# A change to a kernel

A Trainium2 kernel in raw Bass. Each change is traced through the code before it is run; then its result is given, and at the end why.

## The inputs

From the reference program:

~~~python
D_MODEL = 1024
BATCH = 1
SEQ = 512
DEPTH = 1
CHUNK = 64
D_MIX = D_MODEL
D_GMLP = D_MIX // 2
GMLP_GROUPS = 4
GMLP_GROUP_DIM = D_GMLP // GMLP_GROUPS
GMLP_BLOCK = 128
D_SB = D_MIX - D_GMLP
SB_HEADS = 8
SB_HEAD_DIM = D_SB // SB_HEADS
SB_QBLOCK = 128
N_EXPERTS = 64
TOP_K = 8
N_GROUPS = 8
TOPK_GROUPS = 4
D_EXPERT = D_MODEL // 4
D_SHARED = D_EXPERT
ROUTED_SCALE = 2.5
EPS = 1e-6
D_IN = 2 * D_GMLP + 3 * D_SB
kernel_name = 'hybrid_gmlp_stickbreak_moe_block'
_drawn_inputs = setup_inputs
def setup_inputs(seed: int = 0) -> dict:
    key = jax.random.key(seed)
    ks = jax.random.split(key, 24)
    n = lambda k, shape, s: jax.random.normal(k, shape, jnp.float32) * s
    L, D, E, F = DEPTH, D_MODEL, N_EXPERTS, D_EXPERT
    return {
        'x': n(ks[0], (BATCH, SEQ, D), 1.0),
        'c': n(ks[1], (BATCH, D), 1.0),
        'w_ada': n(ks[2], (L, D, 6 * D), 0.5 * D ** -0.5),
        'b_ada': n(ks[3], (L, 6 * D), 0.02),
        'g_pre_mix': 1.0 + n(ks[4], (L, D), 0.02),
        'w_in': n(ks[5], (L, D, D_IN), D ** -0.5),
        'ln_sgu_g': 1.0 + n(ks[6], (L, D_GMLP), 0.02),
        'ln_sgu_b': n(ks[7], (L, D_GMLP), 0.02),
        'w_spatial': n(ks[8], (L, GMLP_GROUPS, GMLP_BLOCK, GMLP_BLOCK), GMLP_BLOCK ** -0.5),
        'b_spatial': 1.0 + n(ks[9], (L, GMLP_GROUPS, GMLP_BLOCK), 0.1),
        'g_branch': 1.0 + n(ks[10], (L, D_MIX), 0.02),
        'w_out': n(ks[11], (L, D_MIX, D), D_MIX ** -0.5),
        'g_post_mix': 1.0 + n(ks[12], (L, D), 0.02),
        'g_pre_ffn': 1.0 + n(ks[13], (L, D), 0.02),
        'w_router': n(ks[14], (L, D, E), D ** -0.5),
        'router_bias': n(ks[15], (L, E), 0.01),
        'w_gate': n(ks[16], (L, E, D, F), D ** -0.5),
        'w_up': n(ks[17], (L, E, D, F), D ** -0.5),
        'w_down': n(ks[18], (L, E, F, D), F ** -0.5),
        'ws_gate': n(ks[19], (L, D, D_SHARED), D ** -0.5),
        'ws_up': n(ks[20], (L, D, D_SHARED), D ** -0.5),
        'ws_down': n(ks[21], (L, D_SHARED, D), D_SHARED ** -0.5),
        'g_post_ffn': 1.0 + n(ks[22], (L, D), 0.02),
    }
def setup_inputs(seed=0):
    import zlib
    import numpy as np
    out = dict(_drawn_inputs(seed))
    spreads = {}
    factors = {'g_pre_mix': 3.143,
     'ln_sgu_g': 6.824,
     'ln_sgu_b': 7.047,
     'g_branch': 4.027,
     'g_post_mix': 3.784,
     'g_post_ffn': 8.0}
    for name, (base, spread) in spreads.items():
        noise = np.random.default_rng([zlib.crc32(name.encode()), seed]).standard_normal(out[name].shape)
        drawn = base * np.exp(spread * noise) if base else spread * noise
        out[name] = __import__('jax').numpy.asarray(drawn.astype(out[name].dtype))
    for name, factor in factors.items():
        out[name] = (out[name] * factor).astype(out[name].dtype)
    return out
~~~

## The kernel

This version passes the check below. Parts that the changes do not touch are left out, as marked.

~~~python
from contextlib import ExitStack
import concourse.bass as bass
from concourse import mybir
F32 = mybir.dt.float32
F32R = mybir.dt.float32r
BF16 = mybir.dt.bfloat16
I32 = mybir.dt.int32
U32 = mybir.dt.uint32
ALU = mybir.AluOpType
ACT = mybir.ActivationFunctionType
AX_X = mybir.AxisListType.X
P = 128
D = 1024
T = 512
TT = T // P
KD = D // P
KH = KD // 2
WO_RING = 3
DG = 512
GROUPS = 4
HEADS = 8
HD = 64
CHUNK = 64
E = 64
TOPK = 8
EG = 8
EPG = E // EG
TOPG = 4
F = 256
KF = F // P
SCALE_ROUTED = 2.5
EPS = 1e-6
NEG = -1.0e30
CAP = 40.0
BANK = 512
OVER = TOPK * T // P
COLS = E + OVER + 2
VC = 6
BIG_ROW = 1 << 17
POOL_K = 2
def block_kernel(nc, x, c, w_ada, b_ada, g_pre_mix, w_in, ln_sgu_g, ln_sgu_b, w_spatial, b_spatial,
                 g_branch, w_out, g_post_mix, g_pre_ffn, w_router, router_bias, w_gate, w_up,
                 w_down, ws_gate, ws_up, ws_down, g_post_ffn, out):
    with ExitStack() as ctx:
        def sem(name):
            return ctx.enter_context(nc.semaphore(name))
        base = 16512
        def at(name, shape, dt, off):
            return nc.alloc_sbuf_tensor_at(name, shape, dt, offset=base + off)
        KB = 1024
        raw = at("raw", [P, 2, 3, 2048], F32, 0)
        whi = at("whi", [P, 2, 3, 2048], F32R, 48 * KB)
        wlo = at("wlo", [P, 2, 3, 2048], F32R, 96 * KB)
        yall = at("yall", [P, TT, 9, D], F32, 0)
        ada = [at("ada0", [P, 2, D], F32, 0), at("ada1", [P, 2, D], F32, 8 * KB),
# ... lines 56 to 88 left out
        hg = at("hg", [P, KD, P], F32, 160 * KB)
        hthi = at("hthi", [P, KD, P], F32R, 164 * KB)
        htlo = at("htlo", [P, KD, P], F32R, 168 * KB)
        ysb = at("ysb", [P, D], F32, 172 * KB)
# ... lines 93 to 106 left out
        smalls = [small0]
        def small(name, shape, dt):
            n = 1
            for s in shape[1:]:
                n *= s
            n *= 2 if dt == BF16 else 4
            t = at(name, shape, dt, smalls[0])
            smalls[0] += -(-n // 32) * 32
            return t
# ... lines 116 to 130 left out
        act_s = small("act_s", [P, KF, P], F32)
        acthi = at("acthi", [P, KF, P], F32R, 184 * KB)
        actlo = at("actlo", [P, KF, P], F32R, 185 * KB)
        sht = at("sht", [P, 2, KF, P], F32, 136 * KB)
        ysh = [at("ysh0", [P, D], F32, 140 * KB), at("ysh1", [P, D], F32, 172 * KB)]
        c_col = small("c_col", [P, KD], F32)
        sc_col = small("sc_col", [P, KD], F32)
        a1c = small("a1c", [P, KD], F32)
        b1c = small("b1c", [P, KD], F32)
        bsc = small("bsc", [P, KD], F32)
        bsh = small("bsh", [P, KD], F32)
        gpm = small("gpm", [P, KD], F32)
        gb = small("gb", [P, KD], F32)
        bsp = small("bsp", [P, GROUPS], F32)
        rb = small("rb", [P, E], F32)
        wr = at("wr", [P, KD, E], F32, 190 * KB)
        stat = small("stat", [P, 6, TT], F32)
        var = small("var", [P, 6, TT], F32)
        root = small("root", [P, 6, TT], F32)
        rs = small("rs", [P, 6, TT], F32)
        nt = small("nt", [P, TT], F32)
        ss16 = small("ss16", [P, TT, 4], F32)
        top2 = at("top2", [P, TT, EG, 8], F32, 186 * KB)
        gs = small("gs", [P, TT, EG], F32)
        gcmp = at("gcmp", [P, TT, EG, EG], F32, 187 * KB)
        gcmp2 = at("gcmp2", [P, TT, EG, EG], F32, 188 * KB)
        gtri = at("gtri", [P, EG, EG], F32, 193 * KB + 512)
        gm = small("gm", [P, TT, EG], F32)
        top8 = small("top8", [P, TT, 8], F32)
        wsum = small("wsum", [P, TT], F32)
        ext = small("ext", [E, 2], F32)
        extb = small("extb", [E, 1], BF16)
        iot32 = small("iot32", [E, OVER], F32)
        iote = small("iote", [E, 1], F32)
        tmp32 = small("tmp32", [E, OVER], F32)
        selx = small("selx", [E, OVER], F32)
        jm = small("jm", [E, OVER], F32)
        nover = small("nover", [1, 1], I32)
        eid = small("eid", [1, OVER], I32)
        offs = small("offs", [P, OVER], F32)
        pair = small("pair", [P, 2], F32)
        inval = small("inval", [P, 1], F32)
        desti = small("desti", [P, 1], I32)
# ... lines 174 to 179 left out
        ps = ctx.enter_context(nc.psum_tensor("ps", [P, 8 * BANK], F32))
        def bank(b, n=1):
            return ps[:, b * BANK:(b + n) * BANK]
        h_rows = nc.dram_tensor("h_rows", [T, D], F32, kind="Internal").ap()
        y_rows = nc.dram_tensor("y_rows", [9 * T, D], F32, kind="Internal").ap()
# ... lines 185 to 253 left out
        sact_ok = sem("sact_ok")
        sat_tr = sem("sat_tr")
        sat_ev = sem("sat_ev")
        sdn_mm = sem("sdn_mm")
        sdn_ev = sem("sdn_ev")
# ... lines 259 to 278 left out
        gathered = sem("gathered")
        ht_tr = sem("ht_tr")
        hthi_ok = sem("hthi_ok")
        htlo_ok = sem("htlo_ok")
        gu_mm = sem("gu_mm")
# ... lines 284 to 294 left out
        ypool_ok = sem("ypool_ok")
        ysum_ok = sem("ysum_ok")
        out_ok = sem("out_ok")
        out_done = sem("out_done")
        ada_v = w_ada.rearrange("(p k) n -> p k n", k=KD)
        win_v = w_in.rearrange("(p k) n -> p k n", k=KD)
        wo_v = w_out.rearrange("(k p) n -> p k n", p=P)
        wg_v = w_gate.rearrange("e (p k) f -> e p (k f)", k=KD)
        wu_v = w_up.rearrange("e (p k) f -> e p (k f)", k=KD)
        wd_v = w_down.rearrange("e (p k) n -> e p (k n)", k=KF)
        y_v = y_rows.rearrange("(r t p) n -> t p r n", r=9, p=P)
        SC1, SH1, GA1, SC2, SH2, GA2 = 1, 0, 2, 4, 3, 5
        def ada_slot(n):
            slots = [m % 3 if m < 9 else m % 2 for m in range(n + 1)]
            same = [m for m in range(n + 1) if slots[m] == slots[n]]
            return slots[n], len(same), same[-2] if len(same) > 1 else None
        CHUNKS = [SC1, SH1, GA1, SC2, SH2, GA2]
        COLG = [DG, 0, 2 * DG, 2 * DG + 512, 2 * DG + 1024]
        PIECES = 2 * len(COLG)
        H1_BANK = [0, 1, 2, 3, 4, 5, 6, 4]
        H2_BANK = [6, 2, 0, 4]
        SH_BANK = [3, 1, 3, 3]
        ZOFF = {3: 0, 2: 512, 0: 896, 1: 1024}
        ZW = {t: P * (t + 1) for t in range(TT)}
        AOFF = {j: ZOFF[TT - 1 - j] for j in range(TT)}
        AW = {j: T - P * j for j in range(TT)}
        ST_X, ST_VS, ST_V, ST_G, ST_S, ST_O = range(6)
        def part(tile, slot, piece, c0, c1):
            if tile is whi:
                piece = (1, 2, 0)[piece]
            if isinstance(slot, int):
                return tile[:, slot, piece, c0:c1]
            return tile[:, bass.ds(slot, 1), piece, c0:c1].rearrange("p s f -> p (s f)")
        def pair_out(ac, A, ct):
            ac.wait_ge(o_mm, 2 * ct + 2)
            if ct >= 1:
                ac.wait_ge(ss_mm, ct)
            A(sq[:, :], bank(6), ACT.Square)
            A(mixhi[1][:, ct, :], bank(6), ACT.Copy, scale=gb[:, 4 + ct:5 + ct]).then_inc(o_ev, 1)
        block = ctx.enter_context(nc.Block())
        @block.sync
        def _(sp):
            sp.dma_start(c_col[:, :], c.rearrange("(p k) -> p k", k=KD)).then_inc(c_in, 16)
# ... lines 338 to 360 left out
            def load_piece(e, slot, sems, p_):
                sp.dma_start(raw[:, slot, p_, :], (wg_v, wu_v, wd_v)[p_][bass.ds(e, 1)].rearrange("e p f -> p (e f)"))\
                  .then_inc(sems[p_], 16)
            def load(e, slot, sems, before):
                for p_ in range(3):
                    before(p_)
                    load_piece(e, slot, sems, p_)
            def freed(n):
                sp.wait_ge(lo_dve, n)
                sp.wait_ge(lo_pool, n)
# ... lines 371 to 413 left out
            def then(ins):
                step[0] += 1
                ins.then_inc(pool_step, 1)
                gp.wait_ge(pool_step, step[0])
            last_row, last_routed = gp.to_reg(T - 1), gp.to_reg(TOPK * T - 1)
            def pick(tile, op, fill, pattern, mult, base_=0):
                return gp.affine_select(out=tile, in_=tile, compare_op=op, fill=fill, base=base_,
                                        pattern=pattern, channel_multiplier=mult)
# ... lines 422 to 477 left out
            def gather(b):
                gp.wait_ge(idx_ok, b + 1)
                gp.sem_inc(gather_go, 1)
                gp.indirect_dma_start(out=hg[:, :, :].rearrange("p k q -> p (k q)"), out_offset=None,
                                      in_=h_rows, in_offset=bass.IndirectOffsetOnAxis(ap=idxg[:, 0:1], axis=0),
                                      bounds_check=last_row, oob_is_err=False).then_inc(gathered, 16)
            def scatter(b):
                gp.wait_ge(y_ok, b + 1)
                gp.wait_ge(idxs_ok, b + 1)
                gp.sem_inc(scatter_go, 1)
                gp.indirect_dma_start(out=y_rows, out_offset=bass.IndirectOffsetOnAxis(ap=idxs[:, 0:1], axis=0),
                                      in_=ysb[:, :], in_offset=None,
                                      bounds_check=last_routed, oob_is_err=False).then_inc(scattered, 16)
            def low_raw(b, wslot, rslot, piece):
                gp.wait_ge(hi_ok, b * 3 + (piece + 1))
                c0 = 2048 - POOL_K * 256
                gp.tensor_tensor(part(wlo, wslot, piece, c0, 2048), raw[:, rslot, piece, c0:2048],
                                 part(whi, wslot, piece, c0, 2048).bitcast(F32), ALU.subtract)\
                  .then_inc(lo_pool, 1)
            def one(b, wslot, rslot, first):
                low_raw(b, wslot, rslot, 0)
                low_raw(b, wslot, rslot, 1)
                gather(b + 1)
                low_raw(b, wslot, rslot, 2)
                if first != 0 and first != 1:
                    scatter(b - 2)
# ... lines 504 to 543 left out
        def _(ac):
            A = nc.scalar.activation
            step = [0]
            def then(ins):
                step[0] += 1
                ins.then_inc(a_step, 1)
                ac.wait_ge(a_step, step[0])
            def load(dst, src):
                ac.dma_start(dst, src).then_inc(vec_in, 16)
            def load_row(dst, src):
                ac.dma_start(dst, src).then_inc(row_in, 16)
# ... lines 555 to 564 left out
            def take_root(st, c0=0, c1=TT):
                roots[0] += 1
                ac.wait_ge(var_ok, roots[0])
                A(root[:, st, c0:c1], var[:, st, c0:c1], ACT.Sqrt).then_inc(root_ok, 1)
            for t in range(TT):
                ac.wait_ge(x_in[t], 16)
                ins = A(junk[:, :], xs[:, t, :], ACT.Square, accum_out=stat[:, ST_X, t:t + 1])
                ins.then_inc(sumsq, 1) if t == TT - 1 else then(ins)
            take_root(ST_X)
            ac.wait_ge(rs_x_ok, 1)
            for t in range(TT):
                A(z1[:, t].rearrange("p k q -> p q k"), xs[:, t, :].rearrange("p (q k) -> p q k", k=KD),
                  ACT.Copy, scale=rs[:, ST_X, t:t + 1]).then_inc(z_ok, 1)
            def piece_high(i):
                ac.wait_ge(win_in[i % 2], 16 * (i // 2 + 1))
                if i >= 2:
                    ac.wait_ge(proj_mm, 4 * (i - 1))
                A(wphi[:, i % 2], wraw[:, i % 2], ACT.Copy).then_inc(wphi_ok, 1)
            ac.wait_ge(ab_ok, 1)
            for k in range(KD):
# ... lines 585 to 591 left out
            def evacuate(g):
                for m in range(4):
# ... lines 594 to 599 left out
                    elif g == 2:
                        ins = A(qt[:, m, :], src, ACT.Copy, scale=HD ** -0.5)
                    elif g == 3:
                        ins = A(kt[:, m, :], src, ACT.Copy)
                    else:
                        ins = A(vv[:, m, :], src, ACT.Copy)
                    ins.then_inc(proj_ev, 1)
            def gated_out(k):
                ac.wait_ge(og_tr, k + 1)
                A(mixhi[0][:, k, :], bank(4 + k % 2), ACT.Copy, scale=gb[:, k:k + 1]).then_inc(og_ev, 1)
            piece_high(1)
            piece_high(2)
# ... lines 612 to 624 left out
            for t in range(TT):
                ins = A(junk[:, 0:DG], v_sb[:, t, :], ACT.Square, accum_out=stat[:, ST_V, t:t + 1])
                ins.then_inc(sumsq, 1) if t == TT - 1 else then(ins)
            take_root(ST_V)
            evacuate(1)
# ... lines 630 to 640 left out
            for t in range(TT):
                ins = A(junk[:, 0:DG], u_sb[:, t, :], ACT.Square, accum_out=stat[:, ST_G, t:t + 1])
                ins.then_inc(sumsq, 1) if t == TT - 1 else then(ins)
            ac.wait_ge(sumsq, 3)
            evacuate(4)
            take_root(ST_G)
            for h in range(HEADS + 1):
# ... lines 648 to 653 left out
                if h >= 1:
                    g = h - 1
                    ac.wait_ge(att_tr, g + 1)
                    if g >= 2:
                        ac.wait_ge(o_mm, g - 1)
                    A(at_sb[:, g % 2, :], ps[:, 3 * BANK:3 * BANK + 1280], ACT.Copy).then_inc(a_ok, 1)
                if h < HEADS:
                    for n in (2 * h, 2 * h + 1):
                        ac.wait_ge(wo_in[n % WO_RING], 16 * (n // WO_RING + 1))
                        A(wohi[:, n // 2, (n % 2) * 512:(n % 2 + 1) * 512], woraw[:, n % WO_RING], ACT.Copy)\
                            .then_inc(wohi_ok, 1)
                if h >= 3 and h % 2 == 1:
                    pair_out(ac, A, (h - 3) // 2)
            pair_out(ac, A, 3)
            take_root(ST_X)
            def shared_silu(t):
                ac.wait_ge(sgu_mm, t + 1)
                if t >= 1:
                    ac.wait_ge(sact_ok, t)
                A(sg[:, :], bank(SH_BANK[t])[:, 0:F], ACT.Silu).then_inc(ssg_ok, 1)
            def shared_evac(t):
                ac.wait_ge(sat_tr, t + 1)
                if t >= 2:
                    ac.wait_ge(sdn_mm, t - 1)
                A(sht[:, t % 2], bank(6)[:, 0:F].rearrange("p (k q) -> p k q", k=KF), ACT.Copy)\
                    .then_inc(sat_ev, 1)
            def shared_rows(t):
                ac.wait_ge(sdn_mm, t + 1)
                if t >= 2:
                    ac.wait_ge(ysh_out[t % 2], 16)
                A(ysh[t % 2][:, :], bank(4, 2), ACT.Copy).then_inc(sdn_ev, 1)
            def high(b, wslot, rslot, piece, landed):
                ac.wait_ge(*landed)
                A(part(whi, wslot, piece, 0, 2048), raw[:, rslot, piece, :], ACT.Copy).then_inc(hi_ok, 1)
            def branch_g(t):
                ac.wait_ge(wo_mm, t + 1)
                if t == 0:
                    ac.wait_ge(rs_g_ok, 1)
                    ac.wait_ge(rs_sb_ok, 1)
                if t >= 2:
                    ac.wait_ge(h2_ok, t - 1)
                b0 = (t % 2) * 4
                A(o_sb[:, t % 2, :], bank(b0, 2), ACT.Copy, scale=rs[:, ST_G, t:t + 1]).then_inc(wo_a, 1)
            def squares_s(t):
                ac.wait_ge(wo_o, t + 1)
                A(junk[:, :], o_sb[:, t % 2, :], ACT.Square, accum_out=stat[:, ST_S, t:t + 1]).then_inc(sumsq, 1)
            def squares_o(t):
                ac.wait_ge(wo_x, t + 1)
                A(junk[:, :], xs[:, t, :], ACT.Square, accum_out=stat[:, ST_O, t:t + 1]).then_inc(sumsq, 1)
            def rows_out(t):
                ac.wait_ge(h2_tr, t + 1)
                A(h2t[:, :, t * P:(t + 1) * P], bank(H2_BANK[t], 2).rearrange("p (k q) -> p k q", k=KD), ACT.Copy)\
                    .then_inc(h2_ev, 1)
            def silu(b):
                ac.wait_ge(gu_mm, b + 1)
                A(sg[:, :], bank(2)[:, 0:F], ACT.Silu).then_inc(silu_ok, 1)
            def ht_high(b):
                ac.wait_ge(ht_tr, b + 1)
                A(hthi[:, :, :], bank(0, 2).rearrange("p (k q) -> p k q", k=KD), ACT.Copy).then_inc(hthi_ok, 1)
            for t in range(TT):
                branch_g(t)
# ... lines 715 to 717 left out
                    take_root(ST_O, t - 1, t)
                squares_s(t)
                take_root(ST_S, t, t + 1)
                if t == TT - 1:
                    rows_out(2)
                squares_o(t)
            take_root(ST_O, TT - 1, TT)
            shared_silu(0)
            high(0, 0, 0, 0, (w_in_sem[0][0], 16))
            rows_out(TT - 1)
            ac.wait_ge(lg_mm, 1)
            A(scores[:, :, :], ps[:, 2 * BANK:2 * BANK + TT * E].rearrange("p (t e) -> p t e", t=TT),
              ACT.Sigmoid).then_inc(sig_ok, 1)
            high(0, 0, 0, 1, (w_in_sem[0][1], 16))
            shared_evac(0)
            shared_silu(1)
            shared_rows(0)
            shared_evac(1)
            high(0, 0, 0, 2, (w_in_sem[0][2], 16))
            shared_rows(1)
            shared_silu(2)
            ac.wait_ge(ht_tr, 1)
            A(hthi[:, :, :], bank(0, 2).rearrange("p (k q) -> p k q", k=KD), ACT.Copy).then_inc(hthi_ok, 1)
            shared_evac(2)
            shared_silu(3)
            high(1, 1, 1, 0, (w_in_sem[1][0], 16))
            high(1, 1, 1, 1, (w_in_sem[1][1], 16))
            ac.wait_ge(sact_ok, TT)
            silu(0)
            shared_evac(3)
            ht_high(1)
            shared_rows(2)
            shared_rows(3)
            ac.wait_ge(ysh_out[0], 16 * TT // 2)
            high(1, 1, 1, 2, (w_in_sem[1][2], 16))
            def y_out(b):
                ac.wait_ge(scattered, b * 16)
                A(ysb[:, :], bank(4, 2), ACT.Copy).then_inc(y_ok, 1)
            def one(b, wslot, rslot, landed, first):
                high(b, wslot, rslot, 0, landed[0])
                high(b, wslot, rslot, 1, landed[1])
                silu(b - 1)
                ht_high(b)
                ac.wait_ge(dn_mm, b - 1)
                high(b, wslot, rslot, 2, landed[2])
                if first:
                    ac.wait_ge(ysh_out[1], 16 * TT // 2)
                    A(ysb[:, :], bank(4, 2), ACT.Copy).then_inc(y_ok, 1)
                else:
                    y_out(b - 2)
            one(2, 0, 0, [(w_in_sem[0][p_], 32) for p_ in range(3)], True)
            one(3, 1, 1, [(w_in_sem[1][p_], 32) for p_ in range(3)], False)
            with ac.Fori(2, E // 2) as i:
# ... lines 771 to 787 left out
        def _(pe):
            mm = pe.matmul
            def transpose(o, i):
                return pe.transpose(o, i, ident[:, :])
            pe.wait_ge(const_ok, 1)
            pe.wait_ge(z_ok, TT)
            def h1_transposes(k):
                for t in range(TT):
                    ins = transpose(bank(H1_BANK[k])[:, t * P:(t + 1) * P], z1[:, t, k, :])
                ins.then_inc(h1_tr, 1)
# ... lines 798 to 808 left out
            def modulation_row(ch):
                pe.wait_ge(acc_ok, ch + 1)
                if ch > 2:
                    pe.wait_ge(row_ok, ch - 2)
                for hf in range(2):
                    ins = mm(bank(6 + hf), ones[:, :], acc[:, ch % 2, hf * 512:(hf + 1) * 512],
                             start=True, stop=True)
                ins.then_inc(mod_mm, 1)
            def project(i):
# ... lines 818 to 822 left out
                for m in range(4):
                    if h == 0 and g >= 1:
                        pe.wait_ge(proj_ev, 4 * (g - 1) + m + 1)
                    for k in range(KH):
                        wh, wl = wphi[:, i % 2, k, :], wplo[:, i % 2, k, :]
                        hh, hl = h1hi[:, KH * h + k, :], h1lo[:, KH * h + k, :]
                        for n, (w, x_) in enumerate(((wh, hh), (wl, hh), (wh, hl))):
                            if g in (2, 3):
                                st, mv = w[:, m * P:(m + 1) * P], x_
                            else:
                                st, mv = x_[:, m * P:(m + 1) * P], w
                            ins = mm(bank(m), st, mv, start=(h == 0 and k == 0 and n == 0),
                                     stop=(h == 1 and k == KH - 1 and n == 2))
                    ins.then_inc(proj_mm, 1)
            def mix(g):
                if g >= 2:
                    pe.wait_ge(og_ok, g - 1)
                mm(bank(4 + g % 2), wspt[:, g, :], v_sb[:, :, g * P:(g + 1) * P], start=True, stop=True)\
                    .then_inc(mixed_mm, 1)
            def gated_tr(k):
                if k >= 2:
                    pe.wait_ge(og_lo, k - 1)
                for t in range(TT):
                    ins = transpose(bank(4 + k % 2)[:, t * P:(t + 1) * P], u_sb[:, t, k * P:(k + 1) * P])
                ins.then_inc(og_tr, 1)
# ... lines 848 to 878 left out
            def scores_mm(h):
                r0, ct = HD * (h % 2), h // 2
                if h >= 1:
                    pe.wait_ge(beta_ok, 2 * h)
                for t in (3, 2, 0, 1):
                    mm(ps[:, ZOFF[t]:ZOFF[t] + ZW[t]], qt[r0:r0 + HD, ct, t * P:(t + 1) * P],
                       kt[r0:r0 + HD, ct, 0:ZW[t]], start=(t != 0), stop=True, skip_group_check=True)
                for t in (3, 2, 0, 1):
                    o = ZOFF[t] + P * t
                    ins = mm(ps[:, o:o + P], identb[:, :], negmask[:, :], start=False, stop=True,
                             skip_group_check=True)
                ins.then_inc(z_mm, 1)
            def weights_tr(h):
                pe.wait_ge(att_ok, h + 1)
                if h >= 1:
                    pe.wait_ge(a_ok, h)
                for t in range(TT):
                    for j in range(t + 1):
                        o = 3 * BANK + AOFF[j] + P * (t - j)
                        i = ZOFF[t] + P * j
                        ins = transpose(ps[:, o:o + P], beta[:, h % 2, i:i + P])
                ins.then_inc(att_tr, 1)
            def values_mm(h):
                r0, ct = HD * (h % 2), h // 2
                pe.wait_ge(a_ok, h + 1)
                if h % 2 == 0 and h >= 2:
                    pe.wait_ge(o_lo, ct)
                for j in range(TT):
                    ins = mm(bank(6)[r0:r0 + HD, j * P:T], vv[:, j, h * HD:(h + 1) * HD],
                             at_sb[:, h % 2, AOFF[j]:AOFF[j] + AW[j]], start=(j == 0), stop=(j == TT - 1),
                             skip_group_check=True)
                ins.then_inc(o_mm, 1)
            def squares_mm(ct):
                pe.wait_ge(o_ev, ct + 1)
                for t in range(TT):
                    ins = mm(ps[:, 7 * BANK + 4 * t + ct:7 * BANK + 4 * t + ct + 1], sq[:, t * P:(t + 1) * P],
                             ones[:, 0:1], start=True, stop=True)
                ins.then_inc(ss_mm, 1)
# ... lines 917 to 949 left out
            def h2_transposes(t):
                pe.wait_ge(h2_ok, t + 1)
                pe.wait_ge(wo_o, (2, 3, 3, 4)[t])
                for k in range(KD):
                    ins = transpose(ps[:, H2_BANK[t] * BANK + k * P:H2_BANK[t] * BANK + (k + 1) * P],
                                    h2p[:, t % 2, k, :])
                ins.then_inc(h2_tr, 1)
            def router(t):
                pe.wait_ge(h2_ev, t + 1)
                for k in range(KD):
                    ins = mm(ps[:, 2 * BANK + t * E:2 * BANK + (t + 1) * E], h2t[:, k, t * P:(t + 1) * P],
                             wr[:, k, :], start=(k == 0), stop=(k == KD - 1))
                if t == TT - 1:
                    ins.then_inc(lg_mm, 1)
            def shared_up(t):
                for k in range(KD):
                    ins = mm(bank(SH_BANK[t]), h2t[:, k, t * P:(t + 1) * P], wsgu[:, :, k, :],
                             start=(k == 0), stop=(k == KD - 1))
                ins.then_inc(sgu_mm, 1)
            def shared_tr(t):
                pe.wait_ge(sact_ok, t + 1)
                if t == 0:
                    pe.wait_ge(h2_ok, TT)
                for k in range(KF):
                    ins = transpose(bank(6)[:, k * P:(k + 1) * P], act_s[:, k, :])
                ins.then_inc(sat_tr, 1)
            def shared_down(t):
                pe.wait_ge(sat_ev, t + 1)
                if t >= 1:
                    pe.wait_ge(sdn_ev, t)
                for hf in range(2):
                    for k in range(KF):
                        ins = mm(bank(4 + hf), sht[:, t % 2, k, :], wsd[:, k, hf * 512:(hf + 1) * 512],
                                 start=(k == 0), stop=(k == KF - 1))
                ins.then_inc(sdn_mm, 1)
            def positions():
                pe.wait_ge(sel_ok, 1)
                for t in range(TT):
                    for t2 in range(t + 1):
                        ins = mm(ps[:, 7 * BANK + t * E:7 * BANK + (t + 1) * E], (ustrb if t2 == t else onesb)[:, :],
                                 selb[:, t2, :], start=(t2 == 0), stop=(t2 == t))
                ins.then_inc(cnt_mm, 1)
            def indices(b):
                pe.wait_ge(onehot_ok, b + 1)
                for t in range(TT):
                    ins = mm(ps[:, 7 * BANK:7 * BANK + VC], s_onehot[:, t, :], vcur[:, t, :],
                             start=(t == 0), stop=(t == TT - 1))
                ins.then_inc(idx_mm, 1)
            def rows_in(b):
                pe.wait_ge(gathered, b * 16 + 16)
                for k in range(KD):
                    ins = transpose(ps[:, k * P:(k + 1) * P], hg[:, k, :])
                ins.then_inc(ht_tr, 1)
            def wpart(tile, slot, lo, n_, k):
                if n_ == 2:
                    q = 1 if tile is whi else 0
                    return tile[:, slot, q:q + 2, k * F:(k + 1) * F] if isinstance(slot, int) else \
                        tile[:, bass.ds(slot, 1), q:q + 2, k * F:(k + 1) * F].rearrange("p s g f -> p (s g) f")
                return part(tile, slot, 2, k * 512, (k + 1) * 512)
            def gate_up(b, slot):
                pe.wait_ge(lo_dve, b * 3 + 2)
                pe.wait_ge(lo_pool, b * 3 + 2)
                pe.wait_ge(htlo_ok, b + 1)
                for k in range(KD):
                    hi, lo = wpart(whi, slot, 0, 2, k), wpart(wlo, slot, 0, 2, k)
                    mm(bank(2), hthi[:, k, :], hi, start=(k == 0), stop=False)
                    mm(bank(2), hthi[:, k, :], lo, start=False, stop=False)
                    ins = mm(bank(2), htlo[:, k, :], hi, start=False, stop=(k == KD - 1))
                ins.then_inc(gu_mm, 1)
# ... lines 1019 to 1031 left out
            def acts_tr(b):
                pe.wait_ge(act_ok, b + 1)
                for k in range(KF):
                    ins = transpose(ps[:, 3 * BANK + k * P:3 * BANK + (k + 1) * P], act_s[:, k, :])
                ins.then_inc(at_tr, 1)
            def one(b, slot, prev, first):
                gate_up(b, slot)
                rows_in(b + 1)
                down(b - 1, prev, first == 1)
                indices(b + 2)
                acts_tr(b)
            out_proj(0)
            out_proj(1)
            out_proj(2)
            h2_transposes(0)
            out_proj(3)
            h2_transposes(1)
            h2_transposes(2)
            pe.wait_ge(h2_ev, 2)
            pe.wait_ge(wsgu_in, 32)
            shared_up(0)
            pe.wait_ge(wr_in, 16)
            router(0)
            router(1)
            h2_transposes(3)
            router(2)
            router(3)
            shared_tr(0)
            shared_up(1)
            pe.wait_ge(wsd_in, 16)
            shared_down(0)
            shared_tr(1)
            positions()
            shared_down(1)
            indices(0)
            shared_up(2)
            indices(1)
            rows_in(0)
            shared_tr(2)
            shared_up(3)
            gate_up(0, 0)
            shared_tr(3)
            rows_in(1)
            shared_down(2)
            acts_tr(0)
            shared_down(3)
            for t in range(TT):
                ins = mm(ps[0:E, 6 * BANK:6 * BANK + 1], selb[:, t, :], onesb[:, 0:1],
                         start=(t == 0), stop=(t == TT - 1))
            ins.then_inc(count_mm, 1)
            indices(2)
            pe.wait_ge(ext_ok, 1)
            mm(ps[0:E, 6 * BANK + 1:6 * BANK + 2], ustrb[0:E, 0:E], extb[:, :], start=True, stop=True)
            mm(ps[0:1, 6 * BANK + 2:6 * BANK + 3], extb[:, :], onesb[0:E, 0:1], start=True, stop=True)\
                .then_inc(start_mm, 1)
            one(1, 1, 0, 1)
            pe.wait_ge(selx_ok, 1)
            mm(ps[0:1, 6 * BANK + 64:6 * BANK + 64 + OVER], iote[:, :], selx[:, :], start=True, stop=True)
            mm(ps[:, 6 * BANK + 128:6 * BANK + 128 + OVER], ones[0:E, :], jm[:, :], start=True, stop=True)\
                .then_inc(over_mm, 1)
            with pe.Fori(1, E // 2) as i:
                for s in range(2):
                    one(i * 2 + s, s, 1 - s, 2)
            pe.wait_ge(over_ok, 1)
            n = pe.value_load(nover[0:1, 0:1], min_val=0, max_val=OVER)
# ... lines 1097 to 1101 left out
        def _(v):
            V = nc.vector
            step = [0]
            def then(ins):
                step[0] += 1
                ins.then_inc(v_step, 1)
                v.wait_ge(v_step, step[0])
            sums = [0]
            vars_ = [0]
            def factor(st, width, c0=0, c1=TT, src=None, wait=True):
# ... lines 1112 to 1114 left out
                vv_, rr, r = var[:, st, c0:c1], root[:, st, c0:c1], rs[:, st, c0:c1]
                V.tensor_scalar(vv_, stat[:, st, c0:c1] if src is None else src, 1.0 / width, EPS,
                                ALU.mult, ALU.add).then_inc(var_ok, 1)
                vars_[0] += 1
# ... lines 1119 to 1125 left out
            def weigh_piece(n):
# ... lines 1127 to 1131 left out
                for r in range(2):
                    k = 2 * q + r
                    src = ada[slot][:, r, :]
                    if k == 0:
                        ins = V.tensor_scalar(acc[:, ch % 2, :], src, sc_col[:, 0:1], None, ALU.mult)
                    else:
                        ins = V.scalar_tensor_tensor(out=acc[:, ch % 2, :], in0=src, scalar=sc_col[:, k:k + 1],
                                                     in1=acc[:, ch % 2, :], op0=ALU.mult, op1=ALU.add)
                    if r == 0:
                        then(ins)
                    else:
                        ins.then_inc(ada_used, 1)
                        v.wait_ge(ada_used, n + 1)
                if q == 3:
                    v.sem_inc(acc_ok, 1)
            def low_out(br, k, src):
                return V.scalar_tensor_tensor(out=mixlo[br][:, k, :], in0=src,
                                              scalar=gb[:, 4 * br + k:4 * br + k + 1],
                                              in1=mixhi[br][:, k, :].bitcast(F32), op0=ALU.mult, op1=ALU.subtract)
            def gated_low(k):
                v.wait_ge(og_ev, k + 1)
                low_out(0, k, bank(4 + k % 2)).then_inc(og_lo, 1)
# ... lines 1154 to 1166 left out
            def piece_low(i):
                v.wait_ge(wphi_ok, i + 1)
                V.tensor_tensor(wplo[:, i % 2, 0:KH // 2], wraw[:, i % 2, 0:KH // 2],
                                wphi[:, i % 2, 0:KH // 2].bitcast(F32), ALU.subtract).then_inc(wplo_dve, 1)
# ... lines 1171 to 1177 left out
            def mod_row(ch, dst, gain, plus_one):
                v.wait_ge(mod_mm, ch + 1)
                if plus_one:
                    ins = V.scalar_tensor_tensor(out=dst[:, :], in0=bank(6, 2), scalar=1.0, in1=dst[:, :],
                                                 op0=ALU.add, op1=ALU.add)
                else:
                    ins = V.tensor_tensor(dst[:, :], bank(6, 2), dst[:, :], ALU.add)
                if gain:
                    then(ins)
                    v.wait_ge(grow_in, 16 * gain)
                    ins = V.tensor_tensor(dst[:, :], dst[:, :], grow[:, :], ALU.mult)
                ins.then_inc(row_ok, 1)
            def gate(g):
                v.wait_ge(mixed_mm, g + 1)
                V.scalar_tensor_tensor(out=u_sb[:, :, g * P:(g + 1) * P],
                                       in0=bank(4 + g % 2).rearrange("p (t q) -> p t q", t=TT),
                                       scalar=bsp[:, g:g + 1], in1=u_sb[:, :, g * P:(g + 1) * P],
                                       op0=ALU.add, op1=ALU.mult).then_inc(og_ok, 1)
            piece_low(1)
            for i in range(2, PIECES):
# ... lines 1198 to 1221 left out
                if i == 4:
                    factor(ST_V, DG)
                    for t in range(TT):
# ... lines 1225 to 1227 left out
                        ins = V.tensor_tensor(v_sb[:, t, :], v_sb[:, t, :], lnb[:, :], ALU.add)
                        ins.then_inc(vn_ok, 1) if t == TT - 1 else then(ins)
                weigh_piece(2 * i + 4)
                weigh_piece(2 * i + 5)
# ... lines 1232 to 1240 left out
            def pair_low(ct):
                v.wait_ge(o_ev, ct + 1)
                low_out(1, ct, bank(6)).then_inc(o_lo, 1)
# ... lines 1244 to 1258 left out
            def project_out(t):
                v.wait_ge(wo_a, t + 1)
                o = o_sb[:, t % 2, :]
                V.scalar_tensor_tensor(out=o, in0=bank((t % 2) * 4 + 2, 2), scalar=rs[:, ST_X, t:t + 1], in1=o,
                                       op0=ALU.mult, op1=ALU.add).then_inc(wo_o, 1)
            def residual(t):
                o = o_sb[:, t % 2, :]
                factor(ST_S, D, t, t + 1)
                then(V.scalar_tensor_tensor(out=o, in0=o, scalar=rs[:, ST_S, t:t + 1], in1=ga1[:, :],
                                            op0=ALU.mult, op1=ALU.mult))
                V.tensor_tensor(xs[:, t, :], xs[:, t, :], o, ALU.add).then_inc(wo_x, 1)
            def second_norm(t):
                o = o_sb[:, t % 2, :]
                factor(ST_O, D, t, t + 1)
                then(V.scalar_tensor_tensor(out=o, in0=xs[:, t, :], scalar=rs[:, ST_O, t:t + 1], in1=a2[:, :],
                                            op0=ALU.mult, op1=ALU.mult))
                if t >= 2:
                    v.wait_ge(h2_out[t % 2], 16)
                    v.wait_ge(h2_tr, t - 1)
                V.tensor_tensor(h2p[:, t % 2].rearrange("p k q -> p q k"),
                                o.rearrange("p (q k) -> p q k", k=KD),
                                b2[:, :].rearrange("p (q k) -> p q k", k=KD), ALU.add).then_inc(h2_ok, 1)
# ... lines 1281 to 1285 left out
            second_norm(TT - 1)
            def shared_act(t):
                v.wait_ge(ssg_ok, t + 1)
                if t >= 1:
                    v.wait_ge(sat_tr, t)
                V.tensor_tensor(act_s[:, :, :].rearrange("p k q -> p q k"),
                                bank(SH_BANK[t])[:, F:2 * F].rearrange("p (q k) -> p q k", k=KF),
                                sg[:, :].rearrange("p (q k) -> p q k", k=KF), ALU.mult).then_inc(sact_ok, 1)
            v.sem_inc(lo_dve, 3)
            shared_act(0)
            v.wait_ge(sig_ok, 1)
            then(V.tensor_tensor(biased[:, :, :], scores[:, :, :],
# ... lines 1298 to 1316 left out
            then(V.tensor_scalar(gm[:, :, :], gm[:, :, :], float(TOPG), None, ALU.is_lt))
            shared_act(1)
            gmb = gm[:, :, :].unsqueeze(3).to_broadcast([P, TT, EG, EPG])
            then(V.tensor_tensor(masked[:, :, :].rearrange("p t (g e) -> p t g e", g=EG),
# ... lines 1321 to 1355 left out
            def over_count():
                v.wait_ge(count_mm, 1)
                cnt = ps[0:E, 6 * BANK:6 * BANK + 1]
                then(V.tensor_scalar(ext[:, 0:1], cnt, 128.5, None, ALU.is_gt))
                for lim in (256.5, 384.5):
                    then(V.scalar_tensor_tensor(out=ext[:, 0:1], in0=cnt, scalar=lim, in1=ext[:, 0:1],
                                                op0=ALU.is_gt, op1=ALU.add))
                V.tensor_copy(extb[:, :], ext[:, 0:1]).then_inc(ext_ok, 1)
            def over_select():
                v.wait_ge(start_mm, 1)
                then(V.tensor_copy(ext[:, 1:2], ps[0:E, 6 * BANK + 1:6 * BANK + 2]))
                V.tensor_copy(nover[:, :], ps[0:1, 6 * BANK + 2:6 * BANK + 3])
                then(V.tensor_scalar(tmp32[:, :], iot32[:, :], ext[:, 1:2], None, ALU.subtract))
                then(V.tensor_scalar(selx[:, :], tmp32[:, :], 0.0, None, ALU.is_ge))
                then(V.scalar_tensor_tensor(out=selx[:, :], in0=tmp32[:, :], scalar=ext[:, 0:1], in1=selx[:, :],
                                            op0=ALU.is_lt, op1=ALU.mult))
                then(V.scalar_tensor_tensor(out=jm[:, :], in0=tmp32[:, :], scalar=1.0, in1=selx[:, :],
                                            op0=ALU.add, op1=ALU.mult))
                V.tensor_scalar(jm[:, :], jm[:, :], -float(P), None, ALU.mult).then_inc(selx_ok, 1)
            def over_tables():
                v.wait_ge(over_mm, 1)
                V.tensor_copy(offs[:, :], ps[:, 6 * BANK + 128:6 * BANK + 128 + OVER])
                V.tensor_copy(eid[:, :], ps[0:1, 6 * BANK + 64:6 * BANK + 64 + OVER]).then_inc(over_ok, 1)
            PER = 6
            def col(tile, b, *rest):
                if isinstance(b, int):
                    return tile[:, b:b + 1]
                return tile[:, bass.ds(b, 1)]
            def onehot(b):
                src = vtab[:, :, b, :] if isinstance(b, int) else \
                    vtab[:, :, bass.ds(b, 1), :].rearrange("p t b v -> p t (b v)")
                V.tensor_copy(vcur[:, :, :], src)
                for t in range(TT):
                    pcol = posb[:, t, b:b + 1] if isinstance(b, int) else posb[:, t, bass.ds(b, 1)]
                    ins = V.tensor_scalar(s_onehot[:, t, :], iotab[:, :], pcol, None, ALU.is_equal)
                ins.then_inc(onehot_ok, 1)
            def tables(b):
                v.wait_ge(idx_mm, b + 1)
                k = [0]
                def chained(ins):
                    k[0] += 1
                    ins.then_inc(v_loop, 1)
                    v.wait_ge(v_loop, b * PER + k[0])
                chained(V.tensor_reduce(pair[:, :], ps[:, 7 * BANK:7 * BANK + VC].rearrange("p (a c) -> p a c", a=2),
                                        AX_X, ALU.add))
                chained(V.tensor_scalar(inval[:, :], pair[:, 0:1], 0.0, float(BIG_ROW), ALU.is_equal, ALU.mult))
                chained(V.scalar_tensor_tensor(out=desti[:, :], in0=pair[:, 0:1], scalar=-1.0, in1=inval[:, :],
                                               op0=ALU.add, op1=ALU.add))
                chained(V.tensor_copy(col(gater, b), pair[:, 1:2]))
                chained(V.tensor_copy(col(destr, b), desti[:, :]))
                chained(V.tensor_scalar(idxg[:, :], desti[:, :], (BIG_ROW >> 1) | (T - 1), None, ALU.bitwise_and))
                assert k[0] == PER
                v.sem_inc(idx_ok, 1)
            def low(b, wslot, rslot, piece):
                v.wait_ge(hi_ok, b * 3 + (piece + 1))
                c1 = 2048 - POOL_K * 256
                V.tensor_tensor(part(wlo, wslot, piece, 0, c1), raw[:, rslot, piece, 0:c1],
                                part(whi, wslot, piece, 0, c1).bitcast(F32), ALU.subtract).then_inc(lo_dve, 1)
            def times_up(b):
                v.wait_ge(silu_ok, b + 1)
                V.scalar_tensor_tensor(out=act_s[:, :, :].rearrange("p k q -> p q k"),
                                       in0=sg[:, :].rearrange("p (q k) -> p q k", k=KF), scalar=col(gater, b),
                                       in1=bank(2)[:, F:2 * F].rearrange("p (q k) -> p q k", k=KF),
                                       op0=ALU.mult, op1=ALU.mult).then_inc(act_ok, 1)
            def ht_low(b):
                v.wait_ge(hthi_ok, b + 1)
                V.tensor_tensor(htlo[:, :, :], bank(0, 2).rearrange("p (k q) -> p k q", k=KD),
                                hthi[:, :, :].bitcast(F32), ALU.subtract).then_inc(htlo_ok, 1)
            def acts_split(b):
                v.wait_ge(at_tr, b + 1)
                src = bank(3)[:, 0:F].rearrange("p (k q) -> p k q", k=KF)
                V.tensor_copy(acthi[:, :, :], src).then_inc(acthi_ok, 1)
                v.wait_ge(acthi_ok, b + 1)
                V.tensor_tensor(actlo[:, :, :], src, acthi[:, :, :].bitcast(F32), ALU.subtract).then_inc(actlo_ok, 1)
            def rows_of(b):
                if not (isinstance(b, int) and b == 0):
                    v.wait_ge(scattered, b * 16)
                V.tensor_copy(idxs[:, :], col(destr, b)).then_inc(idxs_ok, 1)
            def one(b, wslot, rslot):
                low(b, wslot, rslot, 0)
                low(b, wslot, rslot, 1)
                times_up(b - 1)
                ht_low(b)
                tables(b + 1)
                onehot(b + 2)
                low(b, wslot, rslot, 2)
                acts_split(b - 1)
                rows_of(b - 2)
            onehot(0)
            for s in range(2):
                v.wait_ge(h2_out[s], 16 * TT // 2)
            tables(0)
            onehot(1)
            shared_act(2)
            ht_low(0)
            tables(1)
            onehot(2)
            shared_act(3)
            low(1, 1, 1, 0)
            low(1, 1, 1, 1)
            v.wait_ge(sat_tr, TT)
            times_up(0)
            ht_low(1)
            over_count()
            tables(2)
            onehot(3)
            low(1, 1, 1, 2)
            acts_split(0)
            over_select()
            one(2, 0, 0)
            over_tables()
            one(3, 1, 1)
            v.wait_ge(fill_ok, 1)
            with v.Fori(2, E // 2) as i:
                for s in range(2):
                    one(i * 2 + s, s, s)
            n = v.value_load(nover[0:1, 0:1], min_val=0, max_val=OVER)
            with v.If(n > 0):
                with v.Fori(E, n + E) as b:
                    one(b, b % 2, 0)
            times_up(n + (E - 1))
            acts_split(n + (E - 1))
            rows_of(n + (E - 2))
            rows_of(n + (E - 1))
            for t in range(TT):
                for r in (1, 2, 3, 6, 7, 8):
# ... lines 1482 to 1487 left out
                    ins = V.tensor_tensor(yall[:, t, 0, :], yall[:, t, 0, :], yall[:, t, r, :], ALU.add)
                    ins.then_inc(ysum_ok, 1) if r == 8 else then(ins)
                factor(ST_S, D, t, t + 1)
                then(V.scalar_tensor_tensor(out=yall[:, t, 0, :], in0=yall[:, t, 0, :], scalar=rs[:, ST_S, t:t + 1],
                                            in1=ga2[:, :], op0=ALU.mult, op1=ALU.mult))
                V.tensor_tensor(xs[:, t, :], xs[:, t, :], yall[:, t, 0, :], ALU.add).then_inc(out_ok, 1)
_INS = ['x', 'c', 'w_ada', 'b_ada', 'g_pre_mix', 'w_in', 'ln_sgu_g', 'ln_sgu_b', 'w_spatial', 'b_spatial',
        'g_branch', 'w_out', 'g_post_mix', 'g_pre_ffn', 'w_router', 'router_bias', 'w_gate', 'w_up',
        'w_down', 'ws_gate', 'ws_up', 'ws_down', 'g_post_ffn']
def kernel(**inputs):
    import numpy as _np
    import concourse.bacc as _bacc
    from concourse import mybir as _mybir
    from concourse.bass_utils import run_bass_kernel_spmd as _run
    nc = _bacc.Bacc("TRN2", target_bir_lowering=False, num_devices=1)
    arrays, args = {}, []
    for name in _INS:
# ... lines 1505 to 1507 left out
        args.append(nc.dram_tensor(f"in_{name}_dram", a.shape, _mybir.dt.from_np(a.dtype),
                                   kind="ExternalInput").ap())
    args.append(nc.dram_tensor("out_0_dram", (T, D), _mybir.dt.float32, kind="ExternalOutput").ap())
# ... lines 1511 to 1514 left out
~~~

## The check

Each version is built for the chip and then run in the instruction-level simulator with its race detector on. The run must end, and the outputs must be finite and agree with the reference within bounds. A version can fail by a data race, a semaphore race, a deadlock, NaN or inf, wrong values, a read of memory that it has not written, or a refusal by the build. The simulator fills memory that was never written with NaN and refuses most reads of bytes that still belong to an earlier tile.

## Change 1, to the kernel above

~~~diff
--- before.py
+++ after.py
@@ -5,7 +5,6 @@
 F32R = mybir.dt.float32r
 BF16 = mybir.dt.bfloat16
 I32 = mybir.dt.int32
-U32 = mybir.dt.uint32
 ALU = mybir.AluOpType
 ACT = mybir.ActivationFunctionType
 AX_X = mybir.AxisListType.X
@@ -31,7 +30,6 @@
 SCALE_ROUTED = 2.5
 EPS = 1e-6
 NEG = -1.0e30
-CAP = 40.0
 BANK = 512
 OVER = TOPK * T // P
 COLS = E + OVER + 2
@@ -149,7 +147,6 @@
         root = small("root", [P, 6, TT], F32)
         rs = small("rs", [P, 6, TT], F32)
         nt = small("nt", [P, TT], F32)
-        ss16 = small("ss16", [P, TT, 4], F32)
         top2 = at("top2", [P, TT, EG, 8], F32, 186 * KB)
         gs = small("gs", [P, TT, EG], F32)
         gcmp = at("gcmp", [P, TT, EG, EG], F32, 187 * KB)
@@ -313,7 +310,7 @@
         PIECES = 2 * len(COLG)
         H1_BANK = [0, 1, 2, 3, 4, 5, 6, 4]
         H2_BANK = [6, 2, 0, 4]
-        SH_BANK = [3, 1, 3, 3]
+        SH_BANK = [3, 1, 1, 3]
         ZOFF = {3: 0, 2: 512, 0: 896, 1: 1024}
         ZW = {t: P * (t + 1) for t in range(TT)}
         AOFF = {j: ZOFF[TT - 1 - j] for j in range(TT)}
@@ -736,17 +733,16 @@
             high(0, 0, 0, 2, (w_in_sem[0][2], 16))
             shared_rows(1)
             shared_silu(2)
-            ac.wait_ge(ht_tr, 1)
-            A(hthi[:, :, :], bank(0, 2).rearrange("p (k q) -> p k q", k=KD), ACT.Copy).then_inc(hthi_ok, 1)
+            shared_silu(3)
             shared_evac(2)
-            shared_silu(3)
+            ht_high(0)
             high(1, 1, 1, 0, (w_in_sem[1][0], 16))
+            shared_evac(3)
             high(1, 1, 1, 1, (w_in_sem[1][1], 16))
+            shared_rows(2)
             ac.wait_ge(sact_ok, TT)
             silu(0)
-            shared_evac(3)
             ht_high(1)
-            shared_rows(2)
             shared_rows(3)
             ac.wait_ge(ysh_out[0], 16 * TT // 2)
             high(1, 1, 1, 2, (w_in_sem[1][2], 16))
@@ -970,6 +966,8 @@
                 pe.wait_ge(sact_ok, t + 1)
                 if t == 0:
                     pe.wait_ge(h2_ok, TT)
+                else:
+                    pe.wait_ge(sat_ev, t)
                 for k in range(KF):
                     ins = transpose(bank(6)[:, k * P:(k + 1) * P], act_s[:, k, :])
                 ins.then_inc(sat_tr, 1)
@@ -1063,16 +1061,16 @@
             shared_tr(1)
             positions()
             shared_down(1)
+            shared_up(2)
             indices(0)
-            shared_up(2)
+            shared_up(3)
             indices(1)
+            shared_tr(2)
             rows_in(0)
-            shared_tr(2)
-            shared_up(3)
+            shared_tr(3)
+            shared_down(2)
             gate_up(0, 0)
-            shared_tr(3)
             rows_in(1)
-            shared_down(2)
             acts_tr(0)
             shared_down(3)
             for t in range(TT):
@@ -1447,12 +1445,12 @@
             tables(0)
             onehot(1)
             shared_act(2)
+            shared_act(3)
             ht_low(0)
             tables(1)
-            onehot(2)
-            shared_act(3)
             low(1, 1, 1, 0)
             low(1, 1, 1, 1)
+            onehot(2)
             v.wait_ge(sat_tr, TT)
             times_up(0)
             ht_low(1)
~~~

### Trace

1. Hunks in order.
 - `U32` and `CAP` go. `ss16` goes, so later `small` tensors move down 64 bytes.
 - `SH_BANK[2]` goes from 3 to 1.
 - ScalarE: `shared_silu(3)` comes before `shared_evac(2)`, `ht_high(0)` replaces an inline copy, and `shared_evac(3)` and `shared_rows(2)` move up.
 - `shared_tr(t>=1)` gains a `sat_ev` wait.
 - TensorE: `shared_up(2)`, `shared_up(3)`, `shared_tr(2)`, `shared_tr(3)` and `shared_down(2)` move up.
 - VectorE: `shared_act(3)` moves up, and `onehot(2)` goes below two `low` calls.

2. Removed names. No printed line uses them. `ss16` took 4*4*4 = 64 bytes, a multiple of 32, so alignment stays and the region shrinks. Lines 1244 to 1258 are left out; no use can be claimed there.

3. Does `shared_up(2)` overwrite bank 1 while t=1 is still read? `shared_up` has no wait. Ahead of it on TensorE, `shared_tr(1)` waits `sact_ok >= 2`, which `shared_act(1)` sets after reading bank 1; that act itself waited `ssg_ok >= 2`, so the silu read ended too. Both readers are covered.

4. Bank 3 for `shared_up(3)`: its last shared user is t=0, read before `sact_ok` 1. With t=2 now in bank 1, t=3 need not wait for act 2. `acts_tr(0)` writes bank 3 only after `shared_tr(3)` has waited `sact_ok >= 4`. Closed.

5. `rows_in(0)` transposes 8*128 columns into banks 0 and 1, the new home of t=2. Could it meet `shared_silu(2)` or `shared_act(2)`? `shared_tr(2)` now precedes it and waits `sact_ok >= 3`. The Trainium skill's PSUM page makes any two engines in one bank and quadrant a collision; this wait separates them. `rows_in(1)` follows `gate_up(0)`, whose `htlo_ok >= 1` closes both reads of block 0.

6. Bank 6. `shared_tr(3)` now comes before `shared_down(2)`, so the old cover is reduced. The added line `pe.wait_ge(sat_ev, t)` gives `sat_ev >= 3` for t=3: evacuations 0, 1 and 2 are complete. For t=2 it is 2, for t=1 it is 1. The expert counts write bank 6 after `shared_down(3)` and `sat_ev >= 4`.

7. SBUF reuse. `sg`: `shared_silu(3)` waits `sact_ok >= 3`, and `silu(0)` still sits behind `sact_ok >= TT`. `act_s`: `shared_act(3)` waits `sat_tr >= 3`; `times_up(0)` follows `sat_tr >= 4`. `sht`: evac 2 waits `sdn_mm >= 1`, evac 3 waits 2. Output banks 4 and 5: `shared_down(2)` waits `sdn_ev >= 2`, `shared_down(3)` waits 3. `ysh[0]`: `shared_rows(2)` waits `ysh_out[0] >= 16`.

8. Expert-1 splits alias the shared area: `wlo` slot 1 piece 2 spans 136 to 144 KB, over `sht` and `ysh0`. `high(1, 1, 1, 2)` still follows `shared_rows(3)` and the `ysh_out[0]` wait for 32, and `low` waits for it. Pieces 0 and 1 still follow `shared_silu(3)`, hence `sgu_mm >= 4`. No earlier overwrite appears.

9. Indices. `tables(0)`, `onehot(1)`, `ht_low(0)`, `tables(1)` keep their order, so `gather(1)`, after `idx_ok` 2, still follows `rows_in(0)` reading `hg`. `onehot(2)` follows `tables(1)` with `idx_mm >= 2`, so `s_onehot` is free.

10. Cycle, first half? `shared_up(2)`, indices 0, `shared_up(3)`, indices 1 need only `onehot_ok` 1 and 2. ScalarE reaches `shared_silu(2)`; VectorE act 2 sets `sact_ok` 3; silu 3 runs and TensorE's `shared_tr(2)` runs, giving `sat_tr` 3. Act 3 and evac 2 proceed, `rows_in(0)` lets `ht_high(0)` run, then `ht_low(0)`.

11. Second half: `shared_tr(3)` has `sact_ok` 4 and `sat_ev` 3. `shared_down(2)` and `gate_up(0)` need nothing later. `tables(1)` releases `gather(1)` and `rows_in(1)`. On ScalarE evac 3 finds `sat_tr` 4, then `hi_ok` 5 frees both `low` calls and `onehot(2)`. `shared_rows(2)` finds `sdn_mm` 3 and sets `sdn_ev` 3. `silu(0)`, `times_up(0)`, `acts_tr(0)`, `shared_down(3)` follow; `indices(2)` finds `onehot_ok` 3. No cycle on the printed lines. The sync queue's `ysh` stores and the start of the GpSimd queue are left out, but the order of `high(1, 1, 1, 1)` before `shared_rows(2)` is unchanged.

12. Semaphore values: each of `sat_ev`, `sact_ok`, `sgu_mm` has one incrementing engine, and helper calls still run with t ascending, so counts keep their meaning.

13. Forecast: a pass. The riskiest new access is t=2 in bank 1 ahead of `rows_in(0)`; `pe.wait_ge(sact_ok, t + 1)` in `shared_tr(2)` closes it, and the new `sat_ev` wait closes bank 6. Residual risk lies in unprinted queue lines.

Verdict before the run: it passes the check (chance of passing: 88 in 100).

### Result

The version passed the check.

## Why change 1 passed

A near version failed with a data race:

~~~text
PsumBankConflict: PSUM bank conflict (core 0): PE WRITE(ps) and the earlier Activation READ(ps) both use PSUM bank 6, partitions 0-31, and nothing orders them: the earlier instruction is Activation instruction #162 and engine PE is only synchronized with Activation instructions through #161.
Prior Instruction I-1195 : ACT Activation wait:S[sdn_mm]>=1 out=[dt.float32@sht_124_set:[[512, 128], [1, 256]]] in=[dt.float32@ps_set+3072:[[4096, 128], [1, 256]], 0, 1, 0] func=ActivationFunctionType.Copy  update:S[sat_ev]++1
[cut]
~~~

From that version to this one:

~~~diff
--- before.py
+++ after.py
@@ -967,4 +967,6 @@
                 if t == 0:
                     pe.wait_ge(h2_ok, TT)
+                else:
+                    pe.wait_ge(sat_ev, t)
                 for k in range(KF):
                     ins = transpose(bank(6)[:, k * P:(k + 1) * P], act_s[:, k, :])
@@ -1445,6 +1447,6 @@
             shared_act(2)
             shared_act(3)
+            ht_low(0)
             tables(1)
-            ht_low(0)
             low(1, 1, 1, 0)
             low(1, 1, 1, 1)
~~~

The weakest place is bank 6 at t=3. ScalarE now runs `shared_silu(3)` before `shared_evac(2)`. So `pe.wait_ge(sact_ok, t + 1)`, with value 4, proves only that silu 3 ended; evac 2 may still be reading bank 6 when `shared_tr(3)` writes it.

The added `pe.wait_ge(sat_ev, t)`, with value 3, closes this. The near version lacked it. Its message names an Activation read of bank 6 with `wait:S[sdn_mm]>=1` and an update of `sat_ev`. In `shared_evac` that wait value, t - 1, means t=2. The PE write is likely `shared_tr(3)`, since the message does not name it. Synchronization through #161 fits `shared_silu(3)`, one instruction earlier.

For t=1 and t=2 the earlier `shared_down(t - 1)` already waited for the needed `sat_ev`. In the kernel before change 1, evac 2 stood ahead of silu 3 on ScalarE, so `sact_ok >= 4` covered the read.

The deciding rule comes from the message, a bank shared by two engines needs an ordering, and from the Trainium skill's PSUM page, which makes two different engines in one bank and quadrant at once a collision.

The trace in hindsight. The forecast was right. Step 6 decided it: `sat_ev >= 3` for t=3 completes evacuations 0 to 2. Its reason for needing the wait is false: "`shared_tr(3)` now comes before `shared_down(2)`, so the old cover is reduced". The older order was `gate_up(0)`, `shared_tr(3)`, `rows_in(1)`, `shared_down(2)`, so it already came first. The lost cover was evac 2 ahead of silu 3 on ScalarE, which no step states as the loss.

The other counts hold: 64 bytes for `ss16`, 136 to 144 KB for `wlo` slot 1 piece 2, 32 for `ysh_out[0]`. Steps 2 and 11 left unprinted lines open; the simulator pass shows no failure from them there, and nothing about a chip run.

To carry over. When two calls swap places on one engine, list every wait elsewhere that relied on the later call's semaphore to prove the earlier one finished, and check that each shared PSUM bank still has a wait, direct or through another engine, in its place.
